# A change to a kernel

A Trainium2 kernel in raw Bass. Each change is traced through the code before it is run; then its result is given, and at the end why.

## The inputs

From the reference program:

~~~python
D_MODEL = 1024
BATCH = 1
SEQ = 2048
DEPTH = 2
EPS = 1e-6
S5_WIDTH = D_MODEL
S5_GROUP = 16
S5_GROUPS = S5_WIDTH // S5_GROUP
S5_STATE = 64
S5_CHUNK = 128
M_WIDTH = D_MODEL
M_HEADS = 4
M_HEAD_DIM = M_WIDTH // M_HEADS
M_CONV = 4
M_CHUNK = 128
A_HEAD_DIM = 64
A_HEADS = D_MODEL // A_HEAD_DIM
A_KV_HEADS = A_HEADS // 4
A_WINDOW = 128
ROPE_THETA = 500000.0
ROPE_DIM = A_HEAD_DIM // 4
EVEN_IN = 2 * S5_WIDTH + 2 * M_WIDTH
EVEN_OUT = S5_WIDTH + M_WIDTH
A_Q = A_HEADS * A_HEAD_DIM
A_KV = A_KV_HEADS * A_HEAD_DIM
ODD_IN = 2 * A_Q + 2 * A_KV
N_EVEN = (DEPTH + 1) // 2
N_ODD = DEPTH // 2
kernel_name = 'hybrid_s5_mlstm_swa_trunk'
F32 = jnp.float32
~~~

The reference program's inputs, by name, type and shape:

~~~text
x: float32 [1, 2048, 1024]
c: float32 [1, 1024]
positions: int32 [1, 2048]
ada_w: float32 [2, 1024, 3072]
ada_b: float32 [2, 3072]
norm_g: float32 [2, 1024]
ev_w_in: float32 [1, 1024, 4096]
s5_a_re: float32 [1, 64, 64]
s5_a_im: float32 [1, 64, 64]
s5_log_dt: float32 [1, 64]
s5_b_re: float32 [1, 64, 64, 16]
s5_b_im: float32 [1, 64, 64, 16]
s5_c_re: float32 [1, 64, 16, 64]
s5_c_im: float32 [1, 64, 16, 64]
s5_d: float32 [1, 1024]
s5_w_glu: float32 [1, 1024, 1024]
m_conv_w: float32 [1, 4, 1024]
m_conv_b: float32 [1, 1024]
m_wq: float32 [1, 4, 256, 256]
m_wk: float32 [1, 4, 256, 256]
m_wv: float32 [1, 4, 256, 256]
m_wo: float32 [1, 4, 256, 256]
m_w_if: float32 [1, 2048, 8]
m_b_if: float32 [1, 8]
m_norm_g: float32 [1, 4, 256]
m_skip: float32 [1, 1024]
ev_w_out: float32 [1, 2048, 1024]
od_w_in: float32 [1, 1024, 2560]
od_q_norm_g: float32 [1, 64]
od_k_norm_g: float32 [1, 64]
od_sinks: float32 [1, 16]
od_w_out: float32 [1, 1024, 1024]
~~~

## The kernel

This version passes the check below. Parts that the changes do not touch are left out, as marked.

~~~python
import math
from contextlib import ExitStack
import numpy as np
import concourse.bass as bass
from concourse import mybir
ALU = mybir.AluOpType
ACT = mybir.ActivationFunctionType
AX = mybir.AxisListType
F32 = mybir.dt.float32
F32R = mybir.dt.float32r
I32 = mybir.dt.int32
P = 128
D = 1024
KC = D // P
SEQ = 2048
TT = SEQ // P
NB = 4
BT = SEQ // NB
EPS = 1e-6
G = 64
GP = 16
NS = 64
CH = 8
NCH = SEQ // CH
KB = NCH // NB
MH = 4
HD = 256
MC = 128
NMC = SEQ // MC
AH = 16
AKV = 4
AD = 64
# ... lines 33 to 39 left out
ROWS = {}
# ... lines 41 to 43 left out
    ROWS[_name] = _at
# ... lines 45 to 47 left out
EBC, EBS, EAC, EAS, RAD = 640, 656, 672, 688, 704
# ... lines 49 to 73 left out
def exp_steps(nc, link, dst, x, n, r, whole):
    ts, stt = nc.vector.tensor_scalar, nc.vector.scalar_tensor_tensor
# ... lines 76 to 78 left out
    link(stt(out=r, in0=n, scalar=-0.693359375, in1=x, op0=ALU.mult, op1=ALU.add))
    link(stt(out=r, in0=n, scalar=0.693359375 - math.log(2.0), in1=r, op0=ALU.mult, op1=ALU.add))
# ... lines 81 to 85 left out
        link(stt(out=n, in0=n, scalar=1.0 / math.factorial(k), in1=r, op0=ALU.add, op1=ALU.mult))
    link(stt(out=dst, in0=n, scalar=1.0, in1=whole.bitcast(F32), op0=ALU.add, op1=ALU.mult))
class Core:
    pass
def names(nc, ctx):
# ... lines 91 to 93 left out
    def sem(name):
        m.sems.append(nc.alloc_semaphore(name=name))
# ... lines 96 to 104 left out
    m.u_d = dram("u_d", [D, NB, CH, KB])
    m.y_d = dram("y_d", [D, NB, CH, KB])
# ... lines 107 to 127 left out
    m.cols = ctx.enter_context(nc.sbuf_tensor("cols", [P, P], F32))
# ... lines 129 to 138 left out
class Tables:
    def __init__(self, m, ctx):
        self.size = 2 * G * (CH + 1) + 3 * G * CH + 4 * G * GP
        self.region = ctx.enter_context(m.nc.sbuf_tensor("s5_region", [P, self.size], F32))
        at = 0
# ... lines 144 to 153 left out
    tt = nc.vector.tensor_tensor
# ... lines 155 to 160 left out
def powers(nc, L, tab, tw, top):
    tt = nc.vector.tensor_tensor
    n = 1
    while n < top:
        wide = min(n, top - n)
        lo, hi = n + 1, n + 1 + wide
# ... lines 167 to 184 left out
def startup(m, a, t, xring):
    nc = m.nc
    with ExitStack() as ctx:
        sb = lambda n, s, d=F32: ctx.enter_context(nc.sbuf_tensor(n, s, d))
# ... lines 189 to 209 left out
        w_in = [m.sem(f"mod_w_in{k}") for k in range(KC)]
# ... lines 211 to 221 left out
        with nc.Block() as block:
            @block.sync
            def _(sp):
# ... lines 225 to 239 left out
                for k in range(KC // 2):
                    sp.dma_start(wr[k], wv[0, k]).then_inc(w_in[k], 16)
# ... lines 242 to 247 left out
                for k in range(KC // 2, KC):
                    sp.dma_start(wr[k], wv[0, k]).then_inc(w_in[k], 16)
# ... lines 250 to 254 left out
            def _(act):
# ... lines 256 to 260 left out
                nc.scalar.copy(m.cols[:], ps_v[:, 0:P]).then_inc(cols_ready, 1)
# ... lines 262 to 298 left out
            def _(pe):
# ... lines 300 to 319 left out
                for k in (0, 4):
                    for j in range(4):
                        pe.wait_ge(w_in[k + j], 16)
# ... lines 323 to 333 left out
            def _(v):
# ... lines 335 to 338 left out
                stt = nc.vector.scalar_tensor_tensor
# ... lines 340 to 416 left out
GQ = 4
def front(m, a, t, xring):
    nc = m.nc
    with ExitStack() as ctx:
        sb = lambda n, s, d=F32: ctx.enter_context(nc.sbuf_tensor(n, s, d))
# ... lines 422 to 440 left out
        w_in, w_hi, w_lo = m.sem("p1_w_in"), m.sem("p1_w_hi"), m.sem("p1_w_lo")
        g_done, g_read = m.sem("p1_done"), m.sem("p1_read")
# ... lines 443 to 454 left out
        with nc.Block() as block:
            @block.sync
            def _(sp):
                def weights(n):
                    if n:
                        sp.wait_ge(w_lo, n)
                    sp.dma_start(raw[:], w_cols[:, :, column(n):column(n) + P]).then_inc(w_in, 16)
# ... lines 462 to 494 left out
            def _(act):
# ... lines 496 to 513 left out
                def hi(n):
                    act.wait_ge(w_in, 16 * (n + 1))
                    if n >= 2:
                        act.wait_ge(g_done, unit(n - 2, NB - 1) + 1)
                    split_weights_hi(nc, act, raw, whl[n % 2]).then_inc(w_hi, 1)
                def out(n, b):
                    u = unit(n, b)
                    q = u % 2
                    act.wait_ge(g_done, u + 1)
# ... lines 523 to 557 left out
                for n in range(2, FRONT):
                    hi(n + 1)
# ... lines 560 to 567 left out
            def _(pool):
# ... lines 569 to 571 left out
                for i in range(G // GQ):
# ... lines 573 to 575 left out
                    v4 = lambda lo: pack[:, :, lo:lo + P].rearrange("p g (l q) -> p g l q", l=CH)
                    for lo, e, A, B in ((COC, qr, t.cx, t.cy), (COS, nq, t.cy, t.cx)):
                        pool_done.add(nc.gpsimd.tensor_tensor(tmq[0], x(e), c(A), ALU.mult))
                        done = pool_done.add(nc.gpsimd.tensor_tensor(tmq[1], x(qi), c(B), ALU.mult))
# ... lines 580 to 582 left out
                        nc.gpsimd.tensor_tensor(v4(lo), tmq[0], tmq[1], ALU.subtract).then_inc(out_mats, 1)
                        pool.wait_ge(out_mats, 2 * i + (1 if lo == COC else 2))
            @block.vector
            def _(v):
# ... lines 587 to 598 left out
                def parts(b, k):
# ... lines 600 to 604 left out
                    tt(m.hT[b][:, 1, k, :], f[e % 2], m.hT[b][:, 0, k, :].bitcast(F32), ALU.subtract).then_inc(split, 1)
                def lo(n):
                    v.wait_ge(w_hi, n + 1)
                    split_weights_lo(nc, raw, whl[n % 2]).then_inc(w_lo, 1)
                def circles(part):
                    eb = [small[:, :, 16 * j:16 * j + 16] for j in range(2)]
                    ea = [small[:, :, 32 + 16 * j:48 + 16 * j] for j in range(2)]
                    if part == 0:
# ... lines 613 to 628 left out
                        L(tt(ea[0][:, :, 1:2], w[0], w[1], ALU.subtract))
# ... lines 630 to 634 left out
                def natural(i):
                    g4 = slice(GQ * i, GQ * i + GQ)
                    back = lambda tab: tab[:, g4, CH - 1::-1].unsqueeze(3).broadcast_to([P, GQ, CH, GP])
                    ahead = lambda tab: tab[:, g4, 0:CH].unsqueeze(3).broadcast_to([P, GQ, CH, GP])
# ... lines 639 to 641 left out
                    for w, (o, A, B) in enumerate(((nx, t.btx, t.bty), (ny, t.bty, t.btx))):
# ... lines 643 to 646 left out
                        tt(o, *((o, tmp, ALU.subtract) if w else (tmp, o, ALU.add))).then_inc(nat_ready, 1)
                        v.wait_ge(nat_ready, 3 * i + 1 + w)
                    dve.add(tt(tmp, ahead(t.pw[0]), c(t.cx), ALU.mult))
                    if i:
                        v.wait_ge(k_done, i)
                    L(tt(kx, ahead(t.pw[1]), c(t.cy), ALU.mult))
                    tt(kx, tmp, kx, ALU.subtract).then_inc(nat_ready, 1)
                    v.wait_ge(nat_ready, 3 * i + 3)
                lo(0)
                for k in range(KC):
                    parts(0, k)
                lo(1)
# ... lines 659 to 665 left out
                lo(2)
                for n in range(2, FRONT):
                    lo(n + 1)
# ... lines 669 to 673 left out
            def _(pe):
# ... lines 675 to 683 left out
                def product(n, b, k):
# ... lines 685 to 695 left out
                    if k == KC - 1:
                        last.then_inc(g_done, 1)
# ... lines 698 to 731 left out
def split_weights_lo(nc, raw, w):
    return nc.vector.tensor_tensor(w[:, 1], raw[:], w[:, 0].bitcast(F32), ALU.subtract)
# ... lines 734 to 739 left out
def project2(m, a, t):
    nc = m.nc
    SL = 2 * NB
    LAST = SL * KC
    with ExitStack() as ctx:
        sb = lambda n, s, d=F32: ctx.enter_context(nc.sbuf_tensor(n, s, d))
# ... lines 746 to 750 left out
        at = [0]
        def cut(n):
            at[0] += n
            assert at[0] <= t.size
            return t.region[:, at[0] - n:at[0]]
# ... lines 756 to 767 left out
        py = ctx.enter_context(nc.psum_tensor("p2_y", [P, 2, NCH], F32))
        pgate = ctx.enter_context(nc.psum_tensor("p2_gate", [P, BT], F32))
        w_in, w_hi, w_lo = m.sem("p2_w_in"), m.sem("p2_w_hi"), m.sem("p2_w_lo")
        g_done, evac = m.sem("p2_done"), m.sem("p2_evacuated")
# ... lines 772 to 780 left out
        y_out = [m.sem(f"s5_y_out{j}") for j in range(2)]
        tab_ready, tab_free = m.sem("s5_tab_ready"), m.sem("s5_tab_free")
        table, step = Tally(m.sem("s5_table")), Tally(m.sem("p2_step"))
        w_cols = a["ev_w_in"][0].rearrange("(k p) n -> p k n", p=P)
        w2 = a["m_w_if"][0].rearrange("(h k p) n -> k p h n", h=2, p=P)
        section = lambda s: (s // 2) * P + (2 * D if s % 2 else D)
        SECS = 2 * KC
        def block_of(s):
            i, n = divmod(s, SL)
# ... lines 790 to 798 stand in the diff
                        sp.wait_ge(y_done, g - 3)
                    sp.dma_start(us[q].rearrange("r (b k) -> r b k", b=NB), u_rows(m.u_d, g)).then_inc(s5_in[q], 16)
                    sp.dma_start(wt[q][:], m.s5w_d[g]).then_inc(s5_in[q], 16)
                for g in range(3):
                    group(g)
                for s in range(LAST):
                    i, b, is_m, c = block_of(s)
                    if s % SL == 0:
                        if i >= 2:
                            sp.wait_ge(gate_done, i - 1)
                        sp.dma_start(wif[i % 2][:], w2[i]).then_inc(wif_in[i % 2], 16)
                    if b == 0 and s // NB + 1 < SECS:
                        if s:
                            sp.wait_ge(w_lo, s // NB)
                        at_col = section(s // NB + 1)
# ... lines 814 to 819 stand in the diff
                    i, b, is_m, c = block_of(s)
                    bank = pg[s % 4]
                    act.wait_ge(g_done, s + 1)
                    if is_m:
                        q = b
                        if i:
                            act.wait_ge(m_out[q], 16 * i)
# ... lines 827 to 833 left out
                        w0 = ROWS["conv_w"] + i
                        nc.scalar.activation(acc[c % 2], mb[q][:, 0:BT], ACT.Identity, scale=m.cols[:, w0:w0 + 1],
                                             bias=m.cols[:, ROWS["conv_b"] + i:ROWS["conv_b"] + i + 1]).then_inc(tapped, 1)
# ... lines 837 to 858 left out
                def y(g):
                    q = g % 2
                    act.wait_ge(y_done, g + 1)
                    if g >= 2:
                        act.wait_ge(y_out[q], 16 * (g // 2))
                    nc.scalar.copy(yo[q], py[:, q]).then_inc(y_read, 1)
                    act.wait_ge(y_read, g + 1)
                    act.dma_start(u_rows(m.y_d, g), yo[q].rearrange("r (b k) -> r b k", b=NB)).then_inc(y_out[q], 16)
                for s in range(LAST + 3):
                    if 1 <= s <= LAST:
                        evacuate(s - 1)
                    if s < LAST and s % NB == 2 and s // NB + 1 < SECS:
                        w = s // NB + 1
                        act.wait_ge(w_in, 16 * w)
                        if w >= 2:
                            act.wait_ge(g_done, NB * (w - 1))
                        split_weights_hi(nc, act, raw, whl[w % 2]).then_inc(w_hi, 1)
                    if 2 <= s < LAST + 2:
                        y(s - 2)
                    if 2 <= s < LAST + 2:
# ... lines 879 to 885 left out
                for j in range(2):
                    act.wait_ge(st_out[j], 16 * 2 * KC)
                    act.wait_ge(y_out[j], 16 * 4 * KC)
                act.wait_ge(gate_copied, NB)
            @block.gpsimd
            def _(pool):
                for g in range(LAST):
                    q, e = g % 4, g % 2
                    pool.wait_ge(s5_in[q], 32 * (g // 4 + 1))
                    hi = wt[q][:, EAC:EAC + 32].rearrange("p (a x) -> p a x", a=2).unsqueeze(3).broadcast_to([P, 2, 16, 16])
                    lo = lambda at_: wt[q][:, at_:at_ + 16].unsqueeze(1).unsqueeze(1).broadcast_to([P, 2, 16, 16])
                    v4 = lambda x: x.rearrange("p a (x y) -> p a x y", y=16)
                    table.add(nc.gpsimd.tensor_tensor(v4(pt), hi, lo(EBS), ALU.mult))
                    if g >= 2:
                        pool.wait_ge(z_ready, g - 1)
                    done = table.add(nc.gpsimd.tensor_tensor(v4(cs[e]), hi, lo(EBC), ALU.mult))
                    pool.wait_ge(table.sem, done)
                    nc.gpsimd.tensor_tensor(cs[e][:, 0], cs[e][:, 0], pt[:, 1], ALU.subtract).then_inc(tab_ready, 1)
# ... lines 904 to 906 left out
            def _(v):
                tt, stt = nc.vector.tensor_tensor, nc.vector.scalar_tensor_tensor
# ... lines 909 to 936 left out
                def taps(s):
# ... lines 938 to 942 left out
                    for j in range(1, 4):
                        w = ROWS["conv_w"] + KC * j + i
                        ins = stt(out=acc[c % 2], in0=cur[:, j:j + BT], scalar=m.cols[:, w:w + 1], in1=acc[c % 2],
# ... lines 946 to 950 left out
                for s in range(LAST + 3):
                    if s < LAST:
                        carry(s)
                        group(s)
                    if 1 <= s <= LAST:
                        taps(s - 1)
                    if s < LAST and s % NB == 2 and s // NB + 1 < SECS:
# ... lines 958 to 961 left out
            def _(pe):
                mm = nc.tensor.matmul
                def gemm(s):
# ... lines 965 to 970 left out
                    split_product(nc, pg[s % 4][:], lambda part, k: w[:, part, k, :], lambda part, k: x[:, part, k, :]).then_inc(g_done, 1)
# ... lines 972 to 994 left out
                for s in range(LAST + 2):
                    if s < LAST:
                        state(s)
                        gemm(s)
                    if s > SL and s % SL == 1:
                        gate(s // SL - 1)
                    if 1 <= s <= LAST:
                        y(s - 1)
def glu(m, a):
    nc = m.nc
    with ExitStack() as ctx:
# ... lines 1006 to 1012 stand in the diff
        ot = [sb(f"g_o{j}", [P, BT]) for j in range(2)]
        ps = [ctx.enter_context(nc.psum_tensor(f"g_ps{n}", [P, BT], F32)) for n in range(KC)]
        w_in = [m.sem(f"g_w_in{j}") for j in range(2)]
        w_hi, w_lo = m.sem("g_w_hi"), m.sem("g_w_lo")
        y_in, z_in = m.sem("g_y_in"), m.sem("g_z_in")
        y0_in = [m.sem(f"g_y0_in{p}") for p in range(KC // 2)]
        pre, gel, hi, lo = m.sem("g_pre"), m.sem("g_gelu"), m.sem("g_hi"), m.sem("g_lo")
        used, done, sig, gated, stored = m.sem("g_used"), m.sem("g_done"), m.sem("g_sigmoid"), m.sem("g_gated"), m.sem("g_final")
        out = [m.sem(f"g_out{j}") for j in range(2)]
        wv = a["s5_w_glu"][0].rearrange("(k p) n -> k p n", p=P)
        tiled = lambda d_: d_.rearrange("(k p) b j c -> b p k (j c)", p=P)
        yd = m.ys_d.rearrange("(b t) p k c -> k p b t c", b=NB)
# ... lines 1025 to 1031 stand in the diff
        def finish_block(act, b):
            if b + 1 < NB:
                for n in range(KC):
                    gelu(act, b + 1, n)
            for n in range(KC):
                act.wait_ge(done, b * KC + n + 1)
                if b:
                    act.wait_ge(gated, (b - 1) * KC + n + 1)
                nc.scalar.activation(sg[:, n], ps[n][:], ACT.Sigmoid).then_inc(sig, 1)
                if b == NB - 1 and n:
                    store(act, b, n - 1)
            for n in range(KC if b < NB - 1 else 0):
                store(act, b, n)
# ... lines 1045 to 1064 stand in the diff
                    parts(v, b + 1, k)
# ... lines 1066 to 1072 stand in the diff
                tt(ot[n % 2][:].rearrange("p (k j) -> p j k", j=CH), sg[:, n].rearrange("p (j k) -> p j k", j=CH),
                   zt[:, n].rearrange("p (j k) -> p j k", j=CH), ALU.mult).then_inc(stored, 1)
        with nc.Block() as block:
            @block.sync
            def _(sp):
                def y_and_u(b):
                    if b >= 2:
# ... lines 1080 to 1102 stand in the diff
                    if b + 1 < NB:
                        y_and_u(b + 1)
                    z(b)
                sp.wait_ge(w_lo, KC + 2)
                for j, name in enumerate(("m_wq", "m_wk", "m_wv", "m_wo")):
                    sp.dma_start(m.wide[:, 0:8 * HD].rearrange("p (k j e) -> p k j e", k=2, j=4)[:, :, j], a[name][0, 0].rearrange("(k p) e -> p k e", p=P)).then_inc(m.ahead, 16)
                for tile, d_ in zip(m.bridge, (m.xc_d, m.m_d)):
                    sp.dma_start(tile[:].rearrange("p (k t) -> p k t", k=2), d_[0:2 * P, 0:BT].rearrange("(k p) t -> p k t", p=P)).then_inc(m.ahead, 16)
                sp.wait_ge(pre, NB * KC)
                for k in range(4):
                    sp.dma_start(m.row[k], a["ev_w_out"][0, k * P:(k + 1) * P, :]).then_inc(m.ahead_w, 16)
# ... lines 1114 to 1120 stand in the diff
                    weights(k)
                for b in range(NB - 1):
                    finish_block(act, b)
# ... lines 1124 to 1130 stand in the diff
                    parts(v, 0, k)
                for b in range(NB - 1):
                    gate_block(v, b)
            @block.tensor
            def _(pe):
                def product(b, n, k):
                    w = lambda part: wg[:, part, k, n * P:(n + 1) * P]
                    nc.tensor.matmul(ps[n][:], w(0), gh[:, 0, k, :], start=(k == 0), stop=False)
                    nc.tensor.matmul(ps[n][:], w(0), gh[:, 1, k, :], start=False, stop=False)
                    return nc.tensor.matmul(ps[n][:], w(1), gh[:, 0, k, :], start=False, stop=(k == KC - 1))
                for b in range(NB - 1):
                    for k in range(KC):
                        if b == 0:
                            pe.wait_ge(w_lo, k + 3)
                        pe.wait_ge(lo, b * KC + k + 1)
# ... lines 1146 to 1153 left out
                for n in range(KC):
                    pe.wait_ge(sig, (NB - 2) * KC + n + 1)
                    for k in range(KC):
                        if n == 0:
                            pe.wait_ge(lo, (NB - 1) * KC + k + 1)
# ... lines 1159 to 1168 left out
class Gates:
    def __init__(self, m, a, ctx, bank):
        nc, self.m, self.a = m.nc, m, a
        R = self.R = MH * NMC
        sb = lambda n, s, d=F32: ctx.enter_context(nc.sbuf_tensor(n, s, d))
# ... lines 1174 to 1220 left out
    def vector(self, v, part):
# ... lines 1222 to 1224 left out
        tt, stt, ts = nc.vector.tensor_tensor, nc.vector.scalar_tensor_tensor, nc.vector.tensor_scalar
# ... lines 1226 to 1230 left out
        if part == 2:
            v.wait_ge(self.moved, 48)
            L(stt(out=w[0][:], in0=fr, scalar=-1.0, in1=fr, op0=ALU.mult, op1=ALU.min))
            exp_steps(nc, L, w[1][:], w[0][:], w[2][:], run[:], self.whole)
        if part == "2b":
# ... lines 1236 to 1240 left out
            for k in range(15, 1, -2):
                L(stt(out=w[2][:], in0=w[2][:], scalar=1.0 / k, in1=w[1][:], op0=ALU.add, op1=ALU.mult))
            L(stt(out=w[2][:], in0=w[2][:], scalar=1.0, in1=w[0][:], op0=ALU.add, op1=ALU.mult))
            L(ts(w[0][:], fr, 0.0, None, ALU.min))
            L(stt(out=w[0][:], in0=w[2][:], scalar=-2.0, in1=w[0][:], op0=ALU.mult, op1=ALU.add))
            L(nc.vector.memset(w[2][:], 1.0))
            L(nc.vector.tensor_tensor_scan(w[1][:], w[2][:], w[0][:], 0.0, ALU.mult, ALU.add))
            L(tt(q[:, 0, :], self.li, w[1][:], ALU.subtract))
# ... lines 1249 to 1255 left out
        if part == 6:
# ... lines 1257 to 1259 left out
            L(ts(q[:, 1, :], run[:], mcol[:, 0:1], -1.0, ALU.subtract, ALU.mult))
            L(ts(q[:, 2, :], q[:, 0, :], run[:, MC - 1:MC], None, ALU.subtract))
# ... lines 1262 to 1280 left out
def dense(m, a):
# ... lines 1282 to 1284 left out
    with ExitStack() as ctx:
        sb = lambda n, s, d=F32: ctx.enter_context(nc.sbuf_tensor(n, s, d))
        wo = sb("e_wout", [P, 2, KC, D], F32R)
        wo_raw = m.row
        wh = [sb(f"e_wh{j}", [P, 2, 2, 4, HD], F32R) for j in range(2)]
        wh_raw = m.wide[:, 0:8 * HD].rearrange("p (k j e) -> p k j e", k=2, j=4)
        x_raw, m_raw = (t[:].rearrange("p (k t) -> p k t", k=2) for t in m.bridge)
# ... lines 1292 to 1307 left out
        S = lambda names: (m.sem(f"e_{n}") for n in names.split())
        wh_in, wh_hi, wh_lo, x_in, u_hi, u_lo, u_done, g_done, g_read = S("wh_in wh_hi wh_lo x_in u_hi u_lo u_done g_done g_read")
# ... lines 1310 to 1312 left out
        wo_hi, wo_lo, y_in, y_hi, y_lo, t_done, gate_in, scaled, added = S("wo_hi wo_lo y_in y_hi y_lo t_done gate_in scaled added")
# ... lines 1314 to 1317 left out
        by_head = lambda d_: d_.rearrange("(h k p) (b t) -> h b p k t", k=2, p=P, b=NB)
# ... lines 1319 to 1321 left out
        with nc.Block() as block:
            @block.sync
            def _(sp):
# ... lines 1325 to 1333 left out
                def y(t):
                    if t:
                        sp.wait_ge(y_lo, t)
                    sp.dma_start(y_raw[:], m.ys_d[t]).then_inc(y_in, 16)
# ... lines 1338 to 1351 left out
                def next_inputs():
                    for j in range(4):
                        sp.wait_ge(st_out[j], 16 * 2 * (UNITS - NB + 1))
                    for tile, d_ in zip(m.row, (m.ck_d, m.cq_d)):
                        sp.dma_start(tile.rearrange("p (k t) -> p k t", k=KC), d_.rearrange("(k p) (c t) -> c p k t", p=P, t=MC)[0]).then_inc(m.ahead, 16)
                    sp.dma_start(m.gb[:], m.gb_d.rearrange("(h c) t -> c h t", h=MH)[0].partition_broadcast(P)).then_inc(m.ahead, 16)
                    sp.wait_ge(wh_lo, 2 * MH)
                    wide = m.wide[:].rearrange("p (h d) -> p h d", h=MH)
                    sp.dma_start(wide[:, :, 0:HD], m.vo_d[0][:, :, 0:HD]).then_inc(m.ahead, 16)
                    sp.dma_start(wide[:, :, HD + 1:], m.vo_d[0][:, :, HD:]).then_inc(m.ahead, 16)
# ... lines 1362 to 1389 left out
                for k in range(2):
                    sp.dma_start(m.bridge[k][:], next_wov[2 + k]).then_inc(m.ahead_w, 16)
# ... lines 1392 to 1397 left out
            def _(pool):
# ... lines 1399 to 1409 left out
                pool.wait_ge(m.ahead, 16 * 11)
                pool.wait_ge(causal_ready, 2)
                pool.wait_ge(gates.moved, 16)
                nc.gpsimd.tensor_tensor(m.pm0, m.causal[:].unsqueeze(1).broadcast_to([P, MH, MC]), m.gb[:], ALU.subtract).then_inc(masked, 1)
            @block.scalar
            def _(act):
                def head(h, j):
                    act.wait_ge(*((wh_in, 64 * h) if h else (m.ahead, 16 * 6)))
# ... lines 1418 to 1420 left out
                def unit(u):
                    act.wait_ge(*((x_in, 32 * u) if u else (m.ahead, 16 * 6)))
# ... lines 1423 to 1430 left out
                def y(t):
                    act.wait_ge(y_in, 16 * (t + 1))
# ... lines 1433 to 1440 left out
                def result(u, j):
# ... lines 1442 to 1444 left out
                    act.wait_ge(g_done, g + 1)
                    if g >= 4:
                        act.wait_ge(st_out[g % 4], 16 * (g // 4))
                    if j < 4:
                        if j < 2:
                            nc.scalar.activation(s, pg[g % 4][:], ACT.Copy, scale=HD ** -0.5).then_inc(g_read, 1)
# ... lines 1451 to 1454 left out
                    else:
                        s = stage[g % 4]
                        nc.scalar.activation(s[:, HD:2 * HD], pg[g % 4][:, HD:2 * HD], ACT.Sigmoid)
                        nc.scalar.copy(s[:, 0:HD], pg[g % 4][:, 0:HD]).then_inc(g_read, 1)
# ... lines 1459 to 1483 left out
            def _(v):
# ... lines 1485 to 1509 left out
                def residual(t):
# ... lines 1511 to 1517 left out
                    for n in range(2):
                        cols = slice(n * 512, (n + 1) * 512)
                        if t == LASTU:
                            v.wait_ge(t_done, t + 1 + n)
                        tt(up[:, cols], bank(t, n), gate[:, cols], ALU.mult).then_inc(scaled, 1)
                    for n in range(2):
                        cols = slice(n * 512, (n + 1) * 512)
                        v.wait_ge(scaled, 2 * t + n + 1)
                        tt(ht[t % 2][:, cols], ht[t % 2][:, cols], up[:, cols], ALU.add).then_inc(added, 1)
# ... lines 1527 to 1552 left out
            def _(pe):
# ... lines 1554 to 1558 left out
                def unit(u):
                    h = u // NB
                    w = wh[h % 2]
                    for j in range(8):
# ... lines 1563 to 1576 left out
                        last.then_inc(g_done, 1)
# ... lines 1578 to 1601 left out
def cell(m, a):
    nc = m.nc
    HW = HD + 1
    LAST = NMC - 1
    with ExitStack() as ctx:
        sb = lambda n, s, d=F32: ctx.enter_context(nc.sbuf_tensor(n, s, d))
# ... lines 1608 to 1634 left out
        S = lambda names: (m.sem(f"x_{n}") for n in names.split())
# ... lines 1636 to 1652 left out
        with nc.Block() as block:
            @block.sync
            def _(sp):
                def inputs(c):
# ... lines 1657 to 1668 left out
                    sp.dma_start(vo[j][:, :, 0:HD], m.vo_d[c][:, :, 0:HD]).then_inc(v_in[j], 16)
                    sp.dma_start(vo[j][:, :, HW:], m.vo_d[c][:, :, HD:]).then_inc(v_in[j], 16)
# ... lines 1671 to 1720 left out
            def _(pool):
                nc.gpsimd.memset(cst[:], 0.0).then_inc(made, 1)
                for j in range(2):
                    nc.gpsimd.memset(vo[j][:, :, HD:HW], 1.0).then_inc(made, 1)
                pool.wait_ge(made, 3)
                for c in range(1, NMC):
# ... lines 1727 to 1729 left out
                    nc.gpsimd.tensor_tensor(pm[c % 2][:], mask[:].unsqueeze(1).broadcast_to([P, MH, MC]), gb, ALU.subtract).then_inc(masked, 1)
            @block.scalar
            def _(act):
# ... lines 1733 to 1740 left out
                def first(c, h):
# ... lines 1742 to 1745 left out
                    nc.scalar.activation(kw[h % 2][:], KS[h % 2][:, 0:HD], ACT.Copy, scale=col(c, 2, h)).then_inc(kw_ready, 1)
# ... lines 1747 to 1750 left out
                def square(c, h):
                    act.wait_ge(hs_ready, seq(c, h) + 1)
                    nc.scalar.activation(ha[:, h, 0:HD], hs[c % 2][:, h], ACT.Square, accum_out=sm[c % 2][:, 2, h:h + 1]).then_inc(sq_ready, 1)
# ... lines 1754 to 1775 left out
                def norm(c):
# ... lines 1777 to 1781 left out
                    nc.scalar.activation(m.bridge[0][:], ht[c % 2], ACT.Square, accum_out=m.stat[:, 0, c // 4, c % 4:c % 4 + 1]).then_inc(h_squared, 1)
# ... lines 1783 to 1820 left out
            def _(v):
                def L(ins):
                    v.wait_ge(step.sem, step.add(ins))
                tt, stt, ts = nc.vector.tensor_tensor, nc.vector.scalar_tensor_tensor, nc.vector.tensor_scalar
                def weigh(c, h):
# ... lines 1826 to 1832 left out
                    tt(st[h % 2][:], KS[h % 2][:, HD:HD + MC], pm_of(c)[:, h, :], ALU.mult).then_inc(st_ready, 1)
                def state(c, h):
# ... lines 1835 to 1837 left out
                    stt(out=cst[:, h, 0], in0=cst[:, h, 0], scalar=d, in1=C0[:, 0:HW], op0=ALU.mult, op1=ALU.add).then_inc(c_ready, 1)
                    stt(out=cst[:, h, 1], in0=cst[:, h, 1], scalar=d, in1=C1[:, 0:HW], op0=ALU.mult, op1=ALU.add).then_inc(c_ready, 1)
                def output(c, h):
# ... lines 1841 to 1851 left out
                    if h == 0:
                        v.wait_ge(*((v_in[c % 2], 32 * ((c + 1) // 2)) if c else (m.ahead, 16 * 11)))
                        if c >= 2:
                            v.wait_ge(h_turned, 2 * c - 2)
                    stt(out=hs[c % 2][:, h], in0=ha[:, h, 0:HD], scalar=one(1), in1=vo[c % 2][:, h, HW:HW + HD], op0=ALU.mult, op1=ALU.mult).then_inc(hs_ready, 1)
                def variance(c):
                    v.wait_ge(sq_ready, seq(c, MH))
                    ts(sm[c % 2][:, 2], sm[c % 2][:, 2], 1.0 / HD, EPS, ALU.mult, ALU.add).then_inc(var_ready, 1)
# ... lines 1860 to 1883 left out
                def y_part(c):
                    v.wait_ge(y_hi, c + 1)
                    tt(yhl[:, 1], yf[:], yhl[:, 0].bitcast(F32), ALU.subtract).then_inc(y_lo, 1)
                def residual(c, n):
                    v.wait_ge(o_done, 2 * c + n + 1)
                    v.wait_ge(h_in[c % 2], 16 * (c // 2 + 1))
                    cols = ht[c % 2][:, n * 512:(n + 1) * 512]
                    tt(cols, cols, O[n][:], ALU.add).then_inc(added, 1)
                def out_weight(k):
                    v.wait_ge(wo_hi, k + 1)
                    tt(wo[:, 1, k, :], wo_raw[k % 4], wo[:, 0, k, :].bitcast(F32), ALU.subtract).then_inc(wo_lo, 1)
# ... lines 1895 to 1957 left out
            def _(pe):
                mm = nc.tensor.matmul
                def first(c, h):
                    i, j = seq(c, h), c % 2
                    if h == 0:
                        pe.wait_ge(*((c_in[j], 32 * ((c + 1) // 2)) if c else (m.ahead, 16 * 11)))
# ... lines 1964 to 1980 left out
                def second(c, h):
                    i, j = seq(c, h), c % 2
                    pe.wait_ge(kw_ready, i + 1)
                    if h == 0:
                        pe.wait_ge(*((v_in[j], 32 * ((c + 1) // 2)) if c else (m.ahead, 16 * 11)))
# ... lines 1986 to 2004 left out
                def outputs(c, n):
# ... lines 2006 to 2010 left out
                    cols = slice(n * 512, (n + 1) * 512)
# ... lines 2012 to 2053 left out
KINDS = ["z"] * 4 + ["k"] * 2 + ["q"] * 8 + ["v"] * 2 + ["z"] * 4
# ... lines 2055 to 2061 left out
def attend_in(m, a):
# ... lines 2063 to 2071 left out
    with ExitStack() as ctx:
        sb = lambda n, s, d=F32: ctx.enter_context(nc.sbuf_tensor(n, s, d))
# ... lines 2074 to 2101 left out
        S = lambda names: (m.sem(f"a_{n}") for n in names.split())
# ... lines 2103 to 2105 left out
        w_in, w_hi, w_lo, g_done, g_read = S("w_in w_hi w_lo g_done g_read")
# ... lines 2107 to 2125 left out
        with nc.Block() as block:
            @block.sync
            def _(sp):
                def weights(n):
                    if n:
                        sp.wait_ge(w_lo, n)
                    i = PART[n]
                    at = AH * AD + (AKV * AD if KINDS[n] == "v" else 0) + P * i
                    for x in range(2):
                        if KINDS[n] in "qz":
                            src = wq[i // 4 + (3 if KINDS[n] == "z" else 0), i % 4][:, :, x]
                        else:
                            src = wk[:, :, at + AD * x:at + AD * (x + 1)]
                        sp.dma_start(raw[:, :, AD * x:AD * (x + 1)], src).then_inc(w_in, 16)
# ... lines 2140 to 2189 left out
                sp.wait_ge(g_done, UNITS - 2)
# ... lines 2191 to 2197 left out
            def _(act):
# ... lines 2199 to 2208 left out
                def hi(n):
                    act.wait_ge(w_in, 32 * (n + 1))
                    if n >= 2:
                        act.wait_ge(g_done, unit[n - 2, NB - 1] + 1)
                    split_weights_hi(nc, act, raw, whl[n % 2]).then_inc(w_hi, 1)
                def out(n, b):
                    u, kind = unit[n, b], KINDS[n]
                    bank = pg[u % 4][:]
                    act.wait_ge(g_done, u + 1)
# ... lines 2218 to 2272 left out
                def out_weight(k):
                    act.wait_ge(o_gated, k + 1)
                    if k % 4 == 0:
                        act.wait_ge(g_done, unit[N - 1, k // 4] + 1)
# ... lines 2277 to 2302 left out
            def _(pool):
# ... lines 2304 to 2328 left out
                pool.wait_ge(g_done, UNITS - 2)
# ... lines 2330 to 2332 left out
            def _(v):
                def L(ins):
                    v.wait_ge(dve.sem, dve.add(ins))
                tt, ts, stt = nc.vector.tensor_tensor, nc.vector.tensor_scalar, nc.vector.scalar_tensor_tensor
# ... lines 2337 to 2345 left out
                def parts(b, k):
# ... lines 2347 to 2351 left out
                    tt(hT[b][:, 1, k, :], f[e % 2], hT[b][:, 0, k, :].bitcast(F32), ALU.subtract).then_inc(split, 1)
                def lo(n):
# ... lines 2354 to 2391 left out
                def scale_k(c):
# ... lines 2393 to 2395 left out
                    cols = m.kT[:, i, P + BT * b:P + BT * (b + 1)]
                    tt(cols, cols, pt[c % 2][:].rearrange("p a b -> p (a b)"), ALU.mult).then_inc(k_scaled, 1)
# ... lines 2398 to 2402 left out
                def part(k):
                    v.wait_ge(o_hi, k + 1)
                    tt(m.wout[:, k, 1, :], o_raw[k % 4], m.wout[:, k, 0, :].bitcast(F32), ALU.subtract).then_inc(o_lo, 1)
# ... lines 2406 to 2448 left out
            def _(pe):
# ... lines 2450 to 2459 left out
                def product(n, b, k):
# ... lines 2461 to 2471 left out
                    if k == KC - 1:
                        last.then_inc(g_done, 1)
# ... lines 2474 to 2524 left out
def attend(m, a, out):
    nc = m.nc
    STEPS = 4 * TT
    with ExitStack() as ctx:
        sb = lambda n, s, d=F32: ctx.enter_context(nc.sbuf_tensor(n, s, d))
# ... lines 2530 to 2545 left out
        S = lambda names: (m.sem(f"b_{n}") for n in names.split())
# ... lines 2547 to 2552 left out
        tiled = lambda d_: d_.rearrange("(i p) (t c) -> t p i c", p=P, c=P)
# ... lines 2554 to 2556 left out
        with nc.Block() as block:
            @block.sync
            def _(sp):
                def q_tile(t):
                    if t >= 3:
                        sp.wait_ge(s_done, 4 * (t - 2))
                    sp.dma_start(qt[t % 3], tiled(m.q_d)[t]).then_inc(q_in[t % 3], 16)
                def z_tile(t):
                    if t >= 3:
                        sp.wait_ge(y_ready, 4 * (t - 2))
                    sp.dma_start(zt[t % 3], tiled(m.z_d)[t]).then_inc(z_in[t % 3], 16)
# ... lines 2568 to 2627 left out
            def _(v):
# ... lines 2629 to 2631 left out
                def maxima(G):
# ... lines 2633 to 2647 left out
                    dve.add(tt(s[:, 3], sink[:, Q, :, x, :].rearrange("p a r -> p a r"), s[:, 0].rearrange("p (a r) -> p a r", a=2), ALU.subtract))
# ... lines 2649 to 2654 left out
                def y(G):
# ... lines 2656 to 2664 left out
                    tt(yhl[t % 2][:, 1, 2 * g:2 * g + 2, :], yf[G % 2][:], yhl[t % 2][:, 0, 2 * g:2 * g + 2, :].bitcast(F32),
                       ALU.subtract).then_inc(y_lo, 1)
                def output(c):
# ... lines 2668 to 2671 left out
                    cols = ht[t % 3][:, n * 512:(n + 1) * 512]
                    tt(cols, cols, po[n][:], ALU.add).then_inc(o_added, 1)
# ... lines 2674 to 2744 left out
_INS = ['x', 'c', 'positions', 'ada_w', 'ada_b', 'norm_g', 'ev_w_in', 's5_a_re', 's5_a_im', 's5_log_dt',
        's5_b_re', 's5_b_im', 's5_c_re', 's5_c_im', 's5_d', 's5_w_glu', 'm_conv_w', 'm_conv_b',
        'm_wq', 'm_wk', 'm_wv', 'm_wo', 'm_w_if', 'm_b_if', 'm_norm_g', 'm_skip', 'ev_w_out', 'od_w_in',
        'od_q_norm_g', 'od_k_norm_g', 'od_sinks', 'od_w_out']
def trunk(nc, a, out):
    with ExitStack() as ctx:
        m = names(nc, ctx)
        with ExitStack() as own:
            part = 2 * KC * BT
            at = nc.sbuf_base
            m.arena = own.enter_context(nc.sbuf_tensor("arena", [P, NB * part], F32))
            m.hT = [nc.alloc_sbuf_tensor_at(f"hT{b}", [P, 2, KC, BT], F32R, offset=at + 4 * b * part) for b in range(NB)]
            tables = Tables(m, own)
            xring = m.arena[:, KC * 3 * D:].rearrange("p (j d) -> p j d", d=D)
            startup(m, a, tables, xring)
# ... lines 2760 to 2772 stand in the diff
            m.clear()
            m.ada_sum = own.enter_context(nc.sbuf_tensor("ada_sum", [P, 3 * D // 2], F32))
            m.gate0 = own.enter_context(nc.sbuf_tensor("gate_row0", [P, D], F32))
            m.aw = own.enter_context(nc.sbuf_tensor("ada_w1", [P, 3 * D // 2], F32))
            m.gb = own.enter_context(nc.sbuf_tensor("gate_run", [P, MH, MC], F32))
            m.causal = own.enter_context(nc.sbuf_tensor("causal", [P, MC], F32))
            m.pm0 = m.spare[:, D:D + MH * MC].rearrange("p (h t) -> p h t", h=MH)
# ... lines 2780 to 2783 left out
        m.rq = ctx.enter_context(nc.sbuf_tensor("rq", [P, 4, P], F32))
        m.rinv = ctx.enter_context(nc.sbuf_tensor("rinv", [P, BT], F32))
        m.pick = ctx.enter_context(nc.sbuf_tensor("pick", [P, 32], F32))
        part = 2 * KC * BT
        m.gate = ctx.enter_context(nc.sbuf_tensor("gate_row", [P, D], F32))
        m.mask, m.mask0 = (ctx.enter_context(nc.sbuf_tensor(f"mask{j}", [P, 2 * P], F32)) for j in range(2))
        m.sink = ctx.enter_context(nc.sbuf_tensor("sinks", [P, 2, 2, 2, 2], F32))
        m.kT = ctx.enter_context(nc.sbuf_tensor("keys", [P, 2, P + SEQ], F32))
        m.shared_at = nc.sbuf_base
        m.shared = ctx.enter_context(nc.sbuf_tensor("shared", [P, NB * part], F32))
        m.wout = nc.alloc_sbuf_tensor_at("wout", [P, KC, 2, D], F32R, offset=m.shared_at)
        at = 2 * KC * D
        m.vv = m.shared[:, at:at + (TT + 1) * AKV * AD].rearrange("p (t c) -> p t c", c=AKV * AD)
        at += (TT + 1) * AKV * AD
        m.qt0, m.zt0 = (m.shared[:, at + j * D:at + (j + 1) * D].rearrange("p (i c) -> p i c", i=KC) for j in range(2))
        m.shared_used = at + 2 * D
# ... lines 2800 to 2814 left out
~~~

## The check

Each version is built for the chip and then run in the instruction-level simulator with its race detector on. The run must end, and the outputs must be finite and agree with the reference within bounds. A version can fail by a data race, a semaphore race, a deadlock, NaN or inf, wrong values, a read of memory that it has not written, or a refusal by the build. The simulator fills memory that was never written with NaN and refuses most reads of bytes that still belong to an earlier tile.

## Change 1, to the kernel above

~~~diff
--- before.py
+++ after.py
@@ -790,9 +790,20 @@
             return i, n % NB, n >= NB, i * NB + n % NB
         def u_rows(dram, g):
             return dram.rearrange("(g p) b j k -> g p b j k", p=GP)[g].rearrange("p b j k -> j p b k")
+        ahead = [nc.alloc_sbuf_tensor_at(f"ahead_{n}", [P, KC, BT] if n == "u" else [P, 4, BT] if n == "y" else [P, D], F32, offset=m.next_at + o)
+                 for n, o in (("w0", 0), ("w1", 4 * D), ("u", 8 * D), ("y", 24 * D))]
+        tiled = lambda d_: d_.rearrange("(k p) b j c -> b p k (j c)", p=P)[0]
         with nc.Block() as block:
             @block.sync
             def _(sp):
+                def next_stage():
+                    sp.wait_ge(g_done, LAST - NB + 1)
+                    for k in range(2):
+                        sp.dma_start(ahead[k][:], a["s5_w_glu"][0, k * P:(k + 1) * P, :]).then_inc(m.ahead_g, 16)
+                    sp.dma_start(ahead[2][:], tiled(m.u_d)).then_inc(m.ahead_g, 16)
+                    for j in range(2):
+                        sp.wait_ge(y_out[j], 16 * 2 * KC)
+                    sp.dma_start(ahead[3][:], tiled(m.y_d)[:, 0:4]).then_inc(m.ahead_g, 16)
                 def group(g):
                     q = g % 4
                     if g >= 4:
@@ -814,6 +825,7 @@
                         sp.dma_start(raw[:], w_cols[:, :, at_col:at_col + P]).then_inc(w_in, 16)
                     if s + 3 < LAST:
                         group(s + 3)
+                next_stage()
             @block.scalar
             def _(act):
                 def evacuate(s):
@@ -1006,7 +1018,9 @@
         sb = lambda n, s, d=F32: ctx.enter_context(nc.sbuf_tensor(n, s, d))
         raw = [m.bridge[j] for j in range(2)]
         wg = sb("g_w", [P, 2, KC, D], F32R)
-        gt = [sb(f"g_g{j}", [P, KC, BT]) for j in range(2)]
+        gt_low = m.wide[:, 0:4 * BT].rearrange("p (k t) -> p k t", k=4)
+        gt_high, gt_odd = sb("g_g0", [P, 4, BT]), sb("g_g1", [P, KC, BT])
+        gt = lambda b, n: gt_odd[:, n] if b % 2 else gt_low[:, n] if n < 4 else gt_high[:, n - 4]
         ut, zt = m.four[:].rearrange("p (k t) -> p k t", k=KC), sb("g_z", [P, KC, BT])
         gh = sb("g_gh", [P, 2, KC, BT], F32R)
         sg = sb("g_s", [P, KC, BT])
@@ -1025,7 +1039,7 @@
         tt, stt = nc.vector.tensor_tensor, nc.vector.scalar_tensor_tensor
         def gelu(act, b, n):
             act.wait_ge(pre, b * KC + n + 1)
-            nc.scalar.activation(gt[b % 2][:, n], gt[b % 2][:, n], ACT.Gelu_apprx_tanh).then_inc(gel, 1)
+            nc.scalar.activation(gt(b, n), gt(b, n), ACT.Gelu_apprx_tanh).then_inc(gel, 1)
         def store(act, b, n):
             act.wait_ge(stored, b * KC + n + 1)
             act.dma_start(yd[n, :, b], ot[n % 2][:].rearrange("p (t c) -> p t c", c=P)).then_inc(out[n % 2], 16)
@@ -1045,20 +1059,20 @@
             if b == NB - 1:
                 store(act, b, KC - 1)
         def sum_(b, n):
-            stt(out=gt[b % 2][:, n], in0=ut[:, n], scalar=m.cols[:, ROWS["s5_d"] + n:ROWS["s5_d"] + n + 1],
-                in1=gt[b % 2][:, n], op0=ALU.mult, op1=ALU.add).then_inc(pre, 1)
+            stt(out=gt(b, n), in0=ut[:, n], scalar=m.cols[:, ROWS["s5_d"] + n:ROWS["s5_d"] + n + 1],
+                in1=gt(b, n), op0=ALU.mult, op1=ALU.add).then_inc(pre, 1)
         def parts(v, b, k):
             v.wait_ge(gel, b * KC + k + 1)
             if b and k < KC - 1:
                 v.wait_ge(used, (b - 1) * (KC - 1) + k + 1)
             elif b:
                 v.wait_ge(done, b * KC)
-            nc.vector.tensor_copy(gh[:, 0, k], gt[b % 2][:, k]).then_inc(hi, 1)
+            nc.vector.tensor_copy(gh[:, 0, k], gt(b, k)).then_inc(hi, 1)
             v.wait_ge(hi, b * KC + k + 1)
-            tt(gh[:, 1, k], gt[b % 2][:, k], gh[:, 0, k].bitcast(F32), ALU.subtract).then_inc(lo, 1)
+            tt(gh[:, 1, k], gt(b, k), gh[:, 0, k].bitcast(F32), ALU.subtract).then_inc(lo, 1)
         def gate_block(v, b):
             if b + 1 < NB:
-                v.wait_ge(y_in, 32 * (b + 1))
+                v.wait_ge(y_in, (32, 80, 112)[b])
                 for n in range(KC):
                     sum_(b + 1, n)
                 for k in range(KC):
@@ -1066,7 +1080,7 @@
             v.wait_ge(z_in, 16 * (b + 1))
             for n in range(KC):
                 v.wait_ge(sig, b * KC + n + 1)
-                tt(sg[:, n], sg[:, n], gt[b % 2][:, n], ALU.mult).then_inc(gated, 1)
+                tt(sg[:, n], sg[:, n], gt(b, n), ALU.mult).then_inc(gated, 1)
                 v.wait_ge(gated, b * KC + n + 1)
                 if b or n >= 2:
                     v.wait_ge(out[n % 2], 16 * ((b * KC + n) // 2))
@@ -1080,23 +1094,28 @@
                         sp.wait_ge(stored, (b - 1) * KC)
                     if b >= 1:
                         sp.wait_ge(pre, b * KC)
-                    sp.dma_start(gt[b % 2][:], tiled(m.y_d)[b]).then_inc(y_in, 16)
+                    if b % 2:
+                        sp.dma_start(gt_odd[:], tiled(m.y_d)[b]).then_inc(y_in, 16)
+                    else:
+                        sp.dma_start(gt_low, tiled(m.y_d)[b][:, 0:4]).then_inc(y_in, 16)
+                        sp.dma_start(gt_high[:], tiled(m.y_d)[b][:, 4:]).then_inc(y_in, 16)
                     sp.dma_start(ut, tiled(m.u_d)[b]).then_inc(y_in, 16)
                 def z(b):
                     if b >= 1:
                         sp.wait_ge(stored, b * KC)
                     sp.dma_start(zt[:], tiled(m.sz_d)[b]).then_inc(z_in, 16)
                 def first_pair(p):
-                    for tile, d_ in ((gt[0], m.y_d), (ut, m.u_d)):
-                        sp.dma_start(tile[:, 2 * p:2 * p + 2], tiled(d_)[0][:, 2 * p:2 * p + 2]).then_inc(y0_in[p], 16)
+                    sp.dma_start(gt_high[:, 2 * p - 4:2 * p - 2], tiled(m.y_d)[0][:, 2 * p:2 * p + 2]).then_inc(y0_in[p], 16)
                 def weights(k):
                     sp.wait_ge(w_lo, k + 1)
                     sp.dma_start(raw[k % 2][:], wv[k]).then_inc(w_in[k % 2], 16)
                 sp.sem_inc(w_lo, 2)
-                for p in range(KC // 2):
+                for k in range(2, 4):
+                    weights(k)
+                for p in range(2, KC // 2):
                     first_pair(p)
-                    weights(2 * p)
-                    weights(2 * p + 1)
+                for k in range(4, KC):
+                    weights(k)
                 y_and_u(1)
                 z(0)
                 for b in range(1, NB):
@@ -1114,7 +1133,7 @@
             @block.scalar
             def _(act):
                 def weights(k):
-                    act.wait_ge(w_in[k % 2], 16 * (k // 2 + 1))
+                    act.wait_ge(*((w_in[k % 2], 16 * (k // 2)) if k >= 2 else (m.ahead_g, 16 * 4)))
                     nc.scalar.copy(wg[:, 0, k, :], raw[k % 2][:]).then_inc(w_hi, 1)
                 for k in range(KC):
                     gelu(act, 0, k)
@@ -1124,7 +1143,7 @@
             @block.vector
             def _(v):
                 for k in range(KC):
-                    v.wait_ge(y0_in[k // 2], 32)
+                    v.wait_ge(*((y0_in[k // 2], 16) if k >= 4 else (m.ahead_g, 16 * 4)))
                     sum_(0, k)
                     v.wait_ge(w_hi, k + 1)
                     tt(wg[:, 1, k, :], raw[k % 2][:], wg[:, 0, k, :].bitcast(F32), ALU.subtract).then_inc(w_lo, 1)
@@ -2760,13 +2779,16 @@
             m.raw = own.enter_context(nc.sbuf_tensor("w_raw", [P, KC, P], F32))
             m.whl = [own.enter_context(nc.sbuf_tensor(f"w_hl{j}", [P, 2, KC, P], F32R)) for j in range(2)]
             front(m, a, tables, xring)
+            m.ahead_g = nc.alloc_semaphore(name="gate_ahead")
+            m.next_at = at
             project2(m, a, tables)
         m.clear()
         with ExitStack() as own:
             m.ahead = nc.alloc_semaphore(name="loaded_ahead")
+            assert nc.sbuf_base == m.next_at
             m.bridge = [own.enter_context(nc.sbuf_tensor(f"bridge{j}", [P, D], F32)) for j in range(2)]
+            m.four = own.enter_context(nc.sbuf_tensor("four", [P, 4 * D], F32))
             m.wide = own.enter_context(nc.sbuf_tensor("wide", [P, MH * (2 * HD + 1)], F32))
-            m.four = own.enter_context(nc.sbuf_tensor("four", [P, 4 * D], F32))
             m.row = [m.four[:, j * D:(j + 1) * D] for j in range(4)]
             m.ahead_w = nc.alloc_semaphore(name="weights_ahead")
             glu(m, a)
~~~

### Trace

1. The hunks, in order.
- project2: `ahead` puts four tensors at `m.next_at` plus 0, 4D, 8D and 24D bytes. `next_stage` fills them from SP after the main loop.
- glu allocations: even-block `gt` splits into `gt_low` (in `m.wide`) and `gt_high`; odd blocks use `gt_odd`.
- `gelu`, `sum_`, `parts` and `gate_block` index through `gt(b, n)`; the `y_in` targets become 32, 80, 112.
- glu SP: weights 0 and 1, u of block 0, and y pairs 0 and 1 are no longer loaded there.
- glu ACT and DVE: first waits move to `m.ahead_g` at 64; `w_in` counts fall by one DMA; `y0_in` needs 16.
- trunk: `m.ahead_g`, `m.next_at`, an assert, and `four` placed before `wide`.

2. Which bytes do the ahead tensors take? w0 is 0..4096, w1 4096..8192, u (8·512·4 = 16384 B) 8192..24576, y (4·512·4 = 8192 B) 24576..32768. `hT[0]` starts at `at` and holds `2 * KC * BT` = 8192 floats, or 32768 B. The four cover `hT[0]` exactly and leave `hT[1]` alone.

3. Is `hT[0]` still read when SP writes it? LAST = 64 and the wait is `g_done` >= 61. `block_of` gives b = s % 4, so b = 0 last occurs at s = 60, whose `.then_inc(g_done, 1)` makes 61. The PSUM and TensorE pages of the Trainium skill say matmuls complete in program order, so every block-0 product has ended. The operand line of `gemm` is left out, but its `x[:, part, k, :]` has the hT shape. No conflict shows.

4. Is `y_d` complete for what is read? Tiles 0:4 are rows 0..511, groups 0..31, hence 16 stores per parity, or 256. SP waits `16 * 2 * KC` = 256 on each. Can store 32 supply part of that? `y(32)` first waits `y_out[0]` >= 16·16 = 256, so it cannot be in flight before the count is full. Later stores write rows from 512 up, disjoint from the read. `u_d` has no writer in the printed project2 code.

5. Could the added waits deadlock? `next_stage` follows all SP loads, and neither PE nor ACT waits on `ahead_g` in project2. Both targets are passed by work already fed. SP leaves with four DMAs possibly in flight.

6. Do the names in glu match the addresses? The new stack begins at `nc.sbuf_base`, asserted equal to `next_at`. bridge0 is 0, bridge1 4096, `four` 8192..24576, `wide` from 24576. `raw[0]`, `raw[1]`, `ut` and `gt_low` (2048 floats of wide's 2052) therefore line up with w0, w1, u and y. All offsets are multiples of 4096, so padding does not intervene. Shapes [P,4,512] and [P,8,512] agree. The glu private tensors start after `wide`, so in-flight ahead DMAs cannot hit them. Even-block storage shrinks by 8 KiB, so space is not in question.

7. Does `m.clear()` disturb `ahead_g`? The semaphore comes from `nc.alloc_semaphore`, outside the `m.sems` list, as `m.ahead` does. The body of `clear` is left out. `ahead_g` sits between the front and project2 allocations, so a clear by numeric range would reach it; nothing printed shows such a range. That remains a small risk.

8. First trips in glu. DVE k=0 waits `ahead_g` 64, the full sum of four DMAs, then does `sum_(0, 0)` into `gt_low[:,0]` (pre = 1). ACT does gelu, then waits 64 and copies raw[0] (w_hi = 1). DVE writes the lo part, making `w_lo` 3 with SP's 2. SP `weights(2)` waits 3, so raw[0] is free; its DMA makes `w_in[0]` 16. ACT k=2 waits 16·1. k=3 uses `w_in[1]` at 16, k=4 `w_in[0]` at 32, k=7 `w_in[1]` at 48. The counts fit three DMAs per slot.

9. y pairs: `first_pair(2)` writes `gt_high[:, 0:2]` from tiles 4:6, and p=3 writes 2:4 from 6:8. DVE waits `y0_in[2]` or `y0_in[3]` at 16, one DMA each. SP reaches them after `w_lo` >= 4, given by DVE k=1, so there is no cycle. `weights(4)` waits 5, from DVE k=2, which needs only weights(2).

10. `w_lo` now deserves care: did weights 0 and 1 order `sp.sem_inc(w_lo, 2)` before DVE's increments? They did, through `w_in`. Now DVE k=0 and k=1 depend only on `ahead_g`, so they are unordered against that sem_inc. Could PE's `wait_ge(w_lo, 3)` pass early? Without SP's 2, DVE can add at most 2, since k=2 needs SP's `weights(2)` DMA, issued after sem_inc. So 3 implies SP's 2 and DVE k=0; 4 implies k=1; from 5 on the order is complete. Each target is met by one set of increments. The mixed writers are a possible complaint for a strict detector, though not a real early pass.

11. Later blocks. y_in: block 1 adds 32, block 2 adds 48 (80), block 3 adds 32 (112), matching `(32, 80, 112)[b]`. Block 2 loads wait `pre` >= 16, which DVE reaches only past y_in 32; block 3 waits `pre` >= 24, past 80. The counts never mix. `gt_low` and `gt_high` are refilled for b=2 after `stored` >= 8, when the block-0 gate products have ended. `ut` is refilled for b=1 after `pre` >= 8.

12. `gt_low` now shares `m.wide[:, 0:2048]` with the m_wq/m_wk/m_wv/m_wo loads. The visible guard there is only `w_lo` >= 10, which is far too early alone. But SP first runs `z(3)`, which waits `stored` >= 24. That covers all of gate_block(2), the last reader of even `gt`; block 3 uses `gt_odd`. The loads are ordered after every read. Loads into `m.row` wait `pre` >= 32, past the last `ut` read, and bridge loads follow `w_lo` 10.

13. Operand legality: engine reads and writes use fp32 SBUF views with all 128 partitions, and DMA steps partitions only in dim 0. Nothing new is irregular.

14. Weighing: no certain fault was found. The riskiest new access is the early write over `hT[0]`, closed by `sp.wait_ge(g_done, LAST - NB + 1)`, with the reuse of `wide` closed by the `stored` wait in `z(3)`. Doubt remains over the unordered sem_inc on `w_lo` and the unseen `clear`. The forecast is that the version should pass, with a semaphore race the likeliest failure.

Verdict before the run: it passes the check (chance of passing: 68 in 100).

### Result

The version read memory that it had not written, or went out of bounds.

~~~text
RuntimeError: Attempt to read data for sbuf tensor four (id: 65) accessed memory that's potentially conflicting with
  - ahead_u_4383 (line 793, 
~~~

## Trying a fix

The message, cut after line 793, refuses a read through `four` (id 65) of bytes conflicting with `ahead_u_4383`. `next_stage` loads 16384 bytes at `m.next_at + 8 * D` through `ahead_u`; `sum_(0, 0)` reads them as `ut`, a view of the separate tensor `four`. Equal addresses do not carry ownership between tensors. `raw` over w0 and w1 and `gt_low` over y repeat the slip. The change created these aliases. Loading and reading need one handle each, made before project2, with the second stack only reserving the space. Renaming glu's reads alone would miss later users of the same tensors. Separately, step 10's doubt remains: `w_lo` >= 3 counts SP's 2 and DVE k=0, while k=1 is unordered against SP's increment. DVE should supply that 2.

~~~diff
--- before.py
+++ after.py
@@ -791,6 +791,6 @@
         def u_rows(dram, g):
             return dram.rearrange("(g p) b j k -> g p b j k", p=GP)[g].rearrange("p b j k -> j p b k")
-        ahead = [nc.alloc_sbuf_tensor_at(f"ahead_{n}", [P, KC, BT] if n == "u" else [P, 4, BT] if n == "y" else [P, D], F32, offset=m.next_at + o)
-                 for n, o in (("w0", 0), ("w1", 4 * D), ("u", 8 * D), ("y", 24 * D))]
+        ahead = (m.bridge[0][:], m.bridge[1][:], m.four[:].rearrange("p (k t) -> p k t", k=KC),
+                 m.wide[:, 0:4 * BT].rearrange("p (k t) -> p k t", k=4))
         tiled = lambda d_: d_.rearrange("(k p) b j c -> b p k (j c)", p=P)[0]
         with nc.Block() as block:
@@ -800,9 +800,9 @@
                     sp.wait_ge(g_done, LAST - NB + 1)
                     for k in range(2):
-                        sp.dma_start(ahead[k][:], a["s5_w_glu"][0, k * P:(k + 1) * P, :]).then_inc(m.ahead_g, 16)
-                    sp.dma_start(ahead[2][:], tiled(m.u_d)).then_inc(m.ahead_g, 16)
+                        sp.dma_start(ahead[k], a["s5_w_glu"][0, k * P:(k + 1) * P, :]).then_inc(m.ahead_g, 16)
+                    sp.dma_start(ahead[2], tiled(m.u_d)).then_inc(m.ahead_g, 16)
                     for j in range(2):
                         sp.wait_ge(y_out[j], 16 * 2 * KC)
-                    sp.dma_start(ahead[3][:], tiled(m.y_d)[:, 0:4]).then_inc(m.ahead_g, 16)
+                    sp.dma_start(ahead[3], tiled(m.y_d)[:, 0:4]).then_inc(m.ahead_g, 16)
                 def group(g):
                     q = g % 4
@@ -1110,5 +1110,4 @@
                     sp.wait_ge(w_lo, k + 1)
                     sp.dma_start(raw[k % 2][:], wv[k]).then_inc(w_in[k % 2], 16)
-                sp.sem_inc(w_lo, 2)
                 for k in range(2, 4):
                     weights(k)
@@ -1143,4 +1142,5 @@
             @block.vector
             def _(v):
+                v.sem_inc(w_lo, 2)
                 for k in range(KC):
                     v.wait_ge(*((y0_in[k // 2], 16) if k >= 4 else (m.ahead_g, 16 * 4)))
@@ -2782,4 +2782,7 @@
             m.ahead_g = nc.alloc_semaphore(name="gate_ahead")
             m.next_at = at
+            m.bridge = [nc.alloc_sbuf_tensor_at(f"bridge{j}", [P, D], F32, offset=at + 4 * D * j) for j in range(2)]
+            m.four = nc.alloc_sbuf_tensor_at("four", [P, 4 * D], F32, offset=at + 8 * D)
+            m.wide = nc.alloc_sbuf_tensor_at("wide", [P, MH * (2 * HD + 1)], F32, offset=at + 24 * D)
             project2(m, a, tables)
         m.clear()
@@ -2787,7 +2790,5 @@
             m.ahead = nc.alloc_semaphore(name="loaded_ahead")
             assert nc.sbuf_base == m.next_at
-            m.bridge = [own.enter_context(nc.sbuf_tensor(f"bridge{j}", [P, D], F32)) for j in range(2)]
-            m.four = own.enter_context(nc.sbuf_tensor("four", [P, 4 * D], F32))
-            m.wide = own.enter_context(nc.sbuf_tensor("wide", [P, MH * (2 * HD + 1)], F32))
+            own.enter_context(nc.sbuf_tensor("ahead_room", [P, 6 * D + MH * (2 * HD + 1)], F32))
             m.row = [m.four[:, j * D:(j + 1) * D] for j in range(4)]
             m.ahead_w = nc.alloc_semaphore(name="weights_ahead")
~~~

Each early load now writes the tensor that glu reads. The reservation spans 6D + 2052 floats, the same total as before. The last 16 bytes of `wide` lie over `hT[1]`, but `next_stage` writes only its first 2048 floats. With DVE making every `w_lo` increment, counts stay and order is complete. The risks are handles outliving the first stack, `sem_inc` on DVE, and a later fault the first one hid. Chance of passing: 77 in 100.

The patched version passed the check.

The pass confirms the shared handles. They keep the addresses and early DMAs, so they only quiet the check, and the change keeps its overlap; no chip ran it. The doubt of step 10 is about ordering: the wait for `w_lo` >= 3 does not need the increment of k=1, and that increment is ordered after neither this wait nor SP's 2, which is what a race detector may object to. No wait passes early, because 3 cannot be reached without SP's 2 and k=0. Moving the 2 to DVE removes the objection, but it was not tested alone and has no part in the reported fault. "would miss later users" is unproven: the printed later loads use the `m` handles.

## Why change 1 failed

The rule comes from the check's own text: most reads of bytes that still belong to an earlier tile are refused. Before the change, `first_pair` loaded block 0 of u through `ut`, the same handle that `sum_` reads.

A chip would likely take no harm from this (not run): the assert makes the addresses equal, and the reader waits 64, the full count of four DMAs, which the DMA page of the Trainium skill says means the data has landed.

The trace in hindsight. Step 6 went wrong. It found that w0, w1, u and y "line up" with `raw[0]`, `raw[1]`, `ut` and `gt_low`, and took equal addresses as enough. It never asked under which tensor the bytes were written, though the diff shows `alloc_sbuf_tensor_at(f"ahead_{n}"` for the writer and `nc.sbuf_tensor("four"` for the reader. The other printed loads ahead, into `m.wide`, `m.bridge` and `m.row`, use the handles that the next stage reads.

Step 14 repeated the miss by ranking the write over `hT[0]` as riskiest. Its forecast of a pass was wrong, and the reported failure was not the semaphore race that it named as the likeliest. The recounts hold: 61 for `g_done`, 256 for each `y_out`, 32, 80 and 112 for `y_in`, and 24 for `stored`. Step 10 rightly found no real early pass on `w_lo`, but its "Each target is met by one set of increments" is too strong: if k=1 comes before SP's 2, the wait for 3 is met at 4. Neither run reported a race there. The first stopped on the refused read, and `sum_(0, 0)` stands before any of DVE's increments of `w_lo`; the patched version moved the `sem_inc` to DVE. So neither run tests the old order.

To carry over. When a change loads data ahead into memory that a later stage allocates, check that the writer and reader use the same tensor handle; equal addresses and a full semaphore wait do not satisfy this simulator's ownership check.
